# A change to a kernel

A Trainium2 kernel in Tile. Each change is traced through the code before it is run; then its result is given, and at the end why.

## The inputs

From the reference program:

~~~python
D_MODEL = 1024
BATCH = 1
SEQ = 256
DEPTH = 2
CHUNK = 64
N_MEM = 256
D_MIX = D_MODEL
D_GLA = D_MIX // 2
D_SGU = D_MIX - D_GLA
GLA_HEADS = 4
D_QK = D_GLA // 2
GLA_DK = D_QK // GLA_HEADS
GLA_DV = D_GLA // GLA_HEADS
GATE_RANK = 16
GATE_TEMP = 16.0
SGU_GROUPS = 4
SGU_BLOCK = 128
SGU_CH = D_SGU // SGU_GROUPS
XATTN_HEADS = 4
XATTN_DH = D_MODEL // XATTN_HEADS
N_EXPERTS = 16
N_EXPERT_GROUPS = 4
EXPERTS_PER_GROUP = N_EXPERTS // N_EXPERT_GROUPS
TOP_K = 2
D_EXPERT = D_MODEL // 2
DN_ALPHA = (2.0 * DEPTH) ** 0.25
DN_BETA = (8.0 * DEPTH) ** -0.25
LN_EPS = 1e-5
RMS_EPS = 1e-6
D_IN = 2 * D_QK + 2 * D_GLA + GATE_RANK + 2 * D_SGU
N_EVEN = (DEPTH + 1) // 2
N_ODD = DEPTH // 2
HEAD_DIM = 64
NEG = -1e30
BIG = 1e30
NORM_EPS = 1e-6
N_BUCKETS = 32
MAX_DISTANCE = 1024
N_BIAS_HEADS = 8
NSA_HEADS = 8
NSA_KV_HEADS = 2
NSA_GROUP = NSA_HEADS // NSA_KV_HEADS
CMP_LEN = 32
CMP_STRIDE = 16
CMP_HIDDEN = 256
SLC_BLOCK = 64
SLC_TOPN = 16
NSA_WINDOW = 512
NSA_QBLOCK = 128
def setup_inputs(seed=0):
    out = dict(first_inputs(seed))
    for name, value in second_inputs(seed + 1).items():
        if name != "x":
            out[name + "_2"] = value
    return out
def setup_inputs(seed=0):
    import zlib
    import numpy as np
    out = dict(_drawn_inputs(seed))
    spreads = {}
    factors = {'final_norm_2': 2.877,
     'norm_mix_2': 3.256,
     'nsa_pos_k_2': 8.0,
     'mla_q_norm_2': 6.135,
     'mla_kv_norm_2': 6.065,
     'swa_sinks_2': 8.0}
    for name, (base, spread) in spreads.items():
        noise = np.random.default_rng([zlib.crc32(name.encode()), seed]).standard_normal(out[name].shape)
        drawn = base * np.exp(spread * noise) if base else spread * noise
        out[name] = jnp.asarray(drawn.astype(out[name].dtype))
    for name, factor in factors.items():
        out[name] = (out[name] * factor).astype(out[name].dtype)
    return out
~~~

## The kernel

This version passes the check below. Parts that the changes do not touch are left out, as marked.

~~~python
import math
from contextlib import ExitStack
import numpy as np
import concourse.bass as bass
import concourse.tile as tile
from concourse import mybir
from concourse._compat import with_exitstack
FT = mybir.dt.float32
FR = mybir.dt.float32r
BF = mybir.dt.bfloat16
I32 = mybir.dt.int32
AF = mybir.ActivationFunctionType
OP = mybir.AluOpType
AX = mybir.AxisListType
PSUM = bass.MemoryType.PSUM
T = 256
D = 1024
NK = D // 128
E = 16
# ... lines 20 to 51 left out
def kernel_body(ctx: ExitStack, tc: tile.TileContext, a: dict, out: bass.AP, stop=None, skip=0):
    nc = tc.nc
    V, S, G, PE, SP = nc.vector, nc.scalar, nc.gpsimd, nc.tensor, nc.sync
# ... lines 55 to 63 left out
    def t2(name, shape, dt=FT):
        return act.tile(list(shape), dt, name=name, tag="t2", bufs=6)
    def t1(name, shape, dt=FT):
        return act.tile(list(shape), dt, name=name, tag="t1", bufs=6)
    def tiny(name, shape, dt=FT):
        return act.tile(list(shape), dt, name=name, tag="tiny", bufs=12)
    def acc(name, shape=(128, 512)):
        return psum.tile(list(shape), FT, name=name, tag="acc", bufs=4)
    def wk(name, shape=(128, 512)):
        return psum.tile(list(shape), FT, name=name, tag="wk", bufs=3)
    def ov(name, shape=(128, 512)):
        return psum.tile(list(shape), FT, name=name, tag="ov", bufs=1)
# ... lines 76 to 111 left out
        eng.tensor_tensor(lo, src, hi.bitcast(FT), op=OP.subtract)
# ... lines 113 to 122 left out
    def affine(dst, src, scale, bias, eng=None):
# ... lines 124 to 148 left out
    ident = ctile([128, 128], name="ident")
    V.tensor_scalar(ident, jp, 0.0, None, op0=OP.is_equal)
    identr = ctile([128, 128], FR, name="identr")
    V.tensor_copy(identr, ident)
    after = ctile([128, 128], name="after")
    V.tensor_scalar(after, jp, 0.0, None, op0=OP.is_lt)
    V.memset(after[64:128, 0:64], 0.0)
    before = ctile([128, 128], BF, name="before")
    V.tensor_scalar(before, jp, 0.0, None, op0=OP.is_gt)
    flip = ctile([128, 128], name="flip")
    G.iota(flip, pattern=[[1, 128]], base=-127, channel_multiplier=1, allow_small_or_imprecise_dtypes=True)
    V.tensor_scalar(flip, flip, 0.0, None, op0=OP.is_equal)
# ... lines 161 to 172 left out
    slots = ctile([128, 2, 64], name="slots")
    G.iota(slots, pattern=[[0, 2], [1, 64]], base=1, channel_multiplier=0,
           allow_small_or_imprecise_dtypes=True)
    tokid = ctile([128, 1], name="tokid")
    G.iota(tokid, pattern=[[0, 1]], base=0, channel_multiplier=1, allow_small_or_imprecise_dtypes=True)
    zerob = ctile([128, 128], BF, name="zerob")
# ... lines 179 to 190 left out
        for tt in range(2):
# ... lines 192 to 195 left out
        V.tensor_scalar(csn, csn, 1.0, None, op0=OP.add)
        V.reciprocal(csn, csn)
        V.tensor_tensor(cs, csn, col("c", 0, 8), op=OP.mult)
    def tables():
# ... lines 200 to 203 left out
        S.dma_start(rb, bass.AP(tensor=a["rbias"].tensor, offset=a["rbias"].offset, ap=[[0, 128], [E, 2], [1, E]]))
        oh = act.tile([33, 512], FT, name="onehot", tag="t2", bufs=6)
# ... lines 206 to 210 left out
        for n, w in zip(("w_router", "router_w"), raw):
            wr.append(ctile([128, NK, 2 * E], FR, name=n))
            split(wr[-1][:, :, 0:E], wr[-1][:, :, E:2 * E], w)
        vp = wk("vp", (128, 512))
        PE.matmul(vp[0:8, :], tb, oh, start=True, stop=True)
        vr = act.tile([8, 512], FT, name="vr", tag="t2", bufs=6)
        cp(vr, vp[0:8, :])
        S.dma_start(vd, vr)
    def rsqrt(v, n, pre, eps, name="rs"):
        m = tiny(name + "m", [128, n])
        V.tensor_scalar(m, v, pre, eps, op0=OP.mult, op1=OP.add)
        y = tiny(name, [128, n])
        V.tensor_scalar(y.bitcast(I32), m.bitcast(I32), 1, None, op0=OP.arith_shift_right)
        V.tensor_scalar(y.bitcast(I32), y.bitcast(I32), -1.0, 1597463007.0, op0=OP.mult, op1=OP.add)
        V.tensor_scalar(m, m, -0.5, None, op0=OP.mult)
        h = tiny(name + "h", [128, n])
        for _ in range(3):
# ... lines 228 to 235 left out
    def to_T(dst, zs, g, b):
        for q in range(4):
            p = acc("tp", (128, 2, T))
            t = t2("xf", [128, 2, T])
            for j in range(2):
                f = 2 * q + j
                for tt in range(2):
                    PE.transpose(p[:, j, tt * 128:(tt + 1) * 128], zs[tt][:, f * 128:(f + 1) * 128], ident)
# ... lines 244 to 247 left out
    def row_bcast(vec, name):
        t = act.tile([128, D], FT, name=name, tag="b4", bufs=4)
        for q in range(2):
            p = wk("bc", (128, 4, 128))
            for j in range(4):
                PE.transpose(p[:, j, :], vec[:, 4 * q + j:4 * q + j + 1].to_broadcast([128, 128]), ident)
# ... lines 254 to 256 left out
        for tt in range(2):
            SP.dma_start(out[0, tt * 128:(tt + 1) * 128, :], tiles[tt])
    def normalise(x, z, scale, bias, eng):
        for q in range(2):
            s = slice(q * 512, (q + 1) * 512)
            if eng == "S":
                S.activation(z[:, s], x[:, s], AF.Identity, bias=0.0 if bias is None else bias, scale=scale)
            elif bias is None:
                V.tensor_scalar(z[:, s], x[:, s], scale, None, op0=OP.mult)
            else:
                V.tensor_scalar(z[:, s], x[:, s], scale, bias, op0=OP.mult, op1=OP.add)
    def ln_norm(hps, alpha, resid):
        zs = []
        mv = tiny("mv", [128, 2, 2])
        for tt in range(2):
            z = act.tile([128, D], FT, name="z", tag="z", bufs=4)
            st = tiny("st", [128, 2, 6])
            for q in range(2):
                s = slice(q * 512, (q + 1) * 512)
# ... lines 276 to 280 left out
        nb = tiny("nb", [128, 2])
        V.scalar_tensor_tensor(nb, mv[:, :, 0], -1.0, rs, op0=OP.mult, op1=OP.mult)
        for tt in range(2):
# ... lines 284 to 294 left out
    def token_major(zs, l, i, eng=G):
        nonlocal xk
        rows = []
        for j in range(2):
            t = act.tile([128, D], FT, name="lnrow", tag="b4", bufs=4)
            src = a["ln_rows"]
            S.dma_start(t, bass.AP(tensor=src.tensor, offset=src.offset + ((3 * l + i) * 2 + j) * D, ap=[[0, 128], [1, D]]))
            rows.append(t)
        xk = []
        for tt in range(2):
            t = act.tile([128, D], FT, name="xtok", tag="xtok", bufs=2)
# ... lines 306 to 308 left out
    def three(out, lhs, rhs, first, last, **kw):
        for i, (x, y) in enumerate(((0, 0), (0, 1), (1, 0))):
            PE.matmul(out, lhs[x], rhs[y], start=first and i == 0, stop=last and i == 2, **kw)
    def out_proj(o, name, *idx):
        h = [[acc("h") for _ in range(2)] for _ in range(2)]
        for q in range(2):
            for k, wh, wl in cut(name, *idx, cuts=CUT512, i=q):
                for tt in range(2):
                    ts = slice(tt * 128, (tt + 1) * 128)
                    three(h[tt][q], (o[0][:, k, ts], o[1][:, k, ts]), (wh, wl), k == 0, k == NK - 1)
        return h
    def lane(name, shape=(128, 512)):
        turn[2] += 1
        return (wk if turn[2] % 4 else ov)(name, shape)
    def proj_T(w, blocks, src, emit, bank=lane):
        ps = [bank("pj", (128, 2, T)) for _ in range(0, len(blocks), 2)]
        for k, wh, wl in w:
            for j, c in enumerate(blocks):
                cs_ = slice(c, c + 128)
                three(ps[j // 2][:, j % 2, :], (wh[:, cs_], wl[:, cs_]), (src[0][:, k, :], src[1][:, k, :]),
                      k == 0 and j % 2 == 0, k == NK - 1, skip_group_check=True)
        for i, p in enumerate(ps):
            n = min(2, len(blocks) - 2 * i)
            emit(2 * i, n, p[:, :n, :])
    def to(dst, scale=None):
        def emit(j, n, p):
            if scale is None:
                cp(dst[:, j:j + n, :], p)
            else:
                S.activation(dst[:, j:j + n, :], p, AF.Copy, scale=scale)
        return emit
    def proj(w, c0, c1, src, name="pr", bank=lane):
        ps = [bank(name) for _ in range(2)]
        for k, wh, wl in w:
            for tt in range(2):
                ts = slice(tt * 128, (tt + 1) * 128)
                three(ps[tt][:, :c1 - c0], (src[0][:, k, ts], src[1][:, k, ts]), (wh[:, c0:c1], wl[:, c0:c1]),
                      k == 0, k == NK - 1)
        return ps
    def select_top2(p, weigh, name):
        n = 2 * E
        cmp = t1("cmp", [128, 2 * E * 4])
        eq = t1("eq", [128, 2 * E * 4])
        pe = p.rearrange("p t (g e) -> p (t g) e", e=4)
        a0 = pe[:, :, :, None].to_broadcast([128, 8, 4, 4])
        a1 = pe[:, :, None, :].to_broadcast([128, 8, 4, 4])
        c4 = cmp.rearrange("p (g e f) -> p g e f", e=4, f=4)
        e4 = eq.rearrange("p (g e f) -> p g e f", e=4, f=4)
        lo = lower4[:, None, :, :].to_broadcast([128, 8, 4, 4])
        V.tensor_tensor(c4, a1, a0, op=OP.is_gt)
        V.tensor_tensor(e4, a1, a0, op=OP.is_equal)
        V.tensor_tensor(e4, e4, lo, op=OP.mult)
        V.tensor_tensor(c4, c4, e4, op=OP.add)
        rank = tiny("rank", [128, n])
        V.tensor_reduce(rank, cmp.rearrange("p (g f) -> p g f", f=4), axis=AX.X, op=OP.add)
        sel = tiny("sel", [128, n])
        V.tensor_scalar(sel, rank, 2.0, None, op0=OP.is_lt)
        pf = p.rearrange("p t e -> p (t e)")
        sp = tiny("spv", [128, n])
        V.tensor_tensor(sp, sel, pf, op=OP.mult)
        gs = tiny("gs", [128, 8])
        V.tensor_reduce(gs, sp.rearrange("p (g f) -> p g f", f=4), axis=AX.X, op=OP.add)
        g3 = gs.rearrange("p (t g) -> p t g", g=4)
        b0 = g3[:, :, :, None].to_broadcast([128, 2, 4, 4])
        b1 = g3[:, :, None, :].to_broadcast([128, 2, 4, 4])
        gc = tiny("gc", [128, 32])
        ge = tiny("ge", [128, 32])
        gc4 = gc.rearrange("p (t g f) -> p t g f", g=4, f=4)
        ge4 = ge.rearrange("p (t g f) -> p t g f", g=4, f=4)
        lo2 = lower4[:, None, :, :].to_broadcast([128, 2, 4, 4])
        V.tensor_tensor(gc4, b1, b0, op=OP.is_gt)
        V.tensor_tensor(ge4, b1, b0, op=OP.is_equal)
        V.tensor_tensor(ge4, ge4, lo2, op=OP.mult)
        V.tensor_tensor(gc4, gc4, ge4, op=OP.add)
        gr = tiny("gr", [128, 8])
        V.tensor_reduce(gr, gc.rearrange("p (g f) -> p g f", f=4), axis=AX.X, op=OP.add)
        V.tensor_scalar(gr, gr, 1.0, None, op0=OP.is_lt)
        m = tiny("m", [128, 2, E])
        V.tensor_tensor(m.rearrange("p t (g e) -> p (t g) e", e=4), sel.rearrange("p (g e) -> p g e", e=4),
                        gr[:, :, None].to_broadcast([128, 8, 4]), op=OP.mult)
        gate = act.tile([128, 2, E], FT, name="gate", tag="gate", bufs=1)
        V.tensor_tensor(gate, m, weigh, op=OP.mult)
        sm = tiny("gsum", [128, 2])
        V.tensor_reduce(sm, gate, axis=AX.X, op=OP.add)
        V.reciprocal(sm, sm)
        V.tensor_tensor(gate, gate, sm[:, :, None].to_broadcast([128, 2, E]), op=OP.mult)
        return m, gate
    def moe(second, zs, hT, g, b, names, l, between=lambda: None):
        zh, zl = pair("yz", (128, 2, D))
        for tt in range(2):
            V.tensor_copy(zh[:, tt, :], zs[tt])
            G.tensor_tensor(zl[:, tt, :], zs[tt], zh[:, tt, :].bitcast(FT), op=OP.subtract)
        lt = wk("lt", (2 * E, T))
        for k in range(NK):
            for i in range(2):
                PE.matmul(lt, wr[int(second)][:, k, :], hT[i][:, k, :], start=k == 0 and i == 0,
                          stop=k == NK - 1 and i == 1)
        lts = t1("lts", [2 * E, T])
        V.tensor_copy(lts, lt)
        lg = wk("lg", (128, 2, E))
        for tt in range(2):
            PE.matmul(lg[:, tt, :], lts[:, tt * 128:(tt + 1) * 128], twice, start=True, stop=True)
        between()
        p = tiny("prob", [128, 2, E])
        if second:
            aff = tiny("aff", [128, 2, E])
            S.activation(aff, lg, AF.Exp, scale=-1.0)
            V.tensor_scalar(aff, aff, 1.0, None, op0=OP.add)
            V.reciprocal(aff, aff)
            V.tensor_tensor(p, aff, rb[:, 1:2, :].to_broadcast([128, 2, E]), op=OP.add)
            m, gate = select_top2(p, aff, "b")
        else:
            V.tensor_tensor(p, lg, rb[:, 0:1, :].to_broadcast([128, 2, E]), op=OP.add)
            mx = tiny("mx", [128, 2])
            V.tensor_reduce(mx, p, axis=AX.X, op=OP.max)
            V.tensor_tensor(p, p, mx[:, :, None].to_broadcast([128, 2, E]), op=OP.subtract)
# ... lines 425 to 427 left out
            V.tensor_tensor(p, p, mx[:, :, None].to_broadcast([128, 2, E]), op=OP.mult)
            m, gate = select_top2(p, p, "a")
        mb = act.tile([128, 2, E], BF, name="mb", tag="mb", bufs=1)
        V.tensor_copy(mb, m)
        pp = wk("pos", (128, 3, E))
# ... lines 433 to 436 left out
        PE.matmul(pp[:, 2, :], onesb, mb[:, 1, :], start=False, stop=True)
        posm = act.tile([128, 2, E], FT, name="posm", tag="posm", bufs=1)
        V.scalar_tensor_tensor(posm, pp[:, 0:2, :], 1.0, m, op0=OP.add, op1=OP.mult)
        cnt = act.tile([1, E], I32, name="cnt", tag="cnt", bufs=2)
        V.tensor_copy(cnt, pp[0:1, 2, :])
        y = [[acc("y") for _ in range(2)] for _ in range(2)]
        for tt in range(2):
            for c in range(2):
                PE.matmul(y[tt][c], zerob, zerob[:, None, :].to_broadcast([128, 4, 128]), start=True, stop=False, skip_group_check=True)
        def choose(e0, n, pos):
            sel = t2("sel", [128, 2, n * 64], FR)
            for tt in range(2):
                V.tensor_tensor(sel[:, tt, :].rearrange("p (e s) -> p e s", e=n),
                                slots[:, 0:1, :].to_broadcast([128, n, 64]),
                                pos[:, tt, e0:e0 + n, None].to_broadcast([128, n, 64]), op=OP.is_equal)
            return sel
        def gather(sel, xg, w, f0, bank):
            per = 512 // w
            ps = bank("xg", (128, per, w))
            for j in range(per):
                fs = slice((f0 + j) * 128, (f0 + j + 1) * 128)
                for i, z in enumerate((zh, zh, zl, zl)):
                    PE.matmul(ps[:, j, :], z[:, i % 2, fs], sel[:, i % 2, :], start=i == 0, stop=i == 3)
            turn[0] += 1
# ... lines 461 to 509 stand in the diff
                for i in range(2):
                    for c in range(2):
# ... lines 512 to 546 stand in the diff
            return act.tile([128, NK, 256], FT, name="xg", tag="xh" if i % 2 else "xl", bufs=1)
        xg = slots_of(0)
        for f0 in (0, 2):
            gather(sel, xg, 256, f0, wk)
# ... lines 551 to 557 stand in the diff
            ws = (expert(names[0], l, e), expert(names[1], l, e), expert(names[2], l, e, n=D))
            if i == 2 and e + 2 < E:
                nsel = choose(e + 2, 4, posm)
                nxg = slots_of(e // 4 + 1)
# ... lines 562 to 582 stand in the diff
        wa2 = act.tile([17, 256], FT, name="wa2", tag="wa2", bufs=1)
        S.dma_start(wa2, a["w_a2"][:, l])
        wsT = act.tile([128, 4, 128], FT, name="wsT", tag="wsT", bufs=1)
        S.dma_start(wsT, a["w_s"][:, l])
        V.memset(wsT[64:128, :, 0:64], 0.0)
        tm = t2("tm", [128, 4, 128])
        S.dma_start(tm.rearrange("p a b -> p (a b)"),
                    bass.AP(tensor=a["b_s"].tensor, offset=a["b_s"].offset + 512 * l, ap=[[0, 128], [1, 512]]))
        rw = acc("rw", (128, 4, 128))
        PE.matmul(rw.rearrange("p a b -> p (a b)"), onesf, wsT.rearrange("p g t -> p (g t)"),
                  start=True, stop=True)
        for gi in range(4):
            V.scalar_tensor_tensor(tm[:, gi, :], rw[:, gi, :], col(f"sgu_b{l}", gi), tm[:, gi, :],
                                   op0=OP.mult, op1=OP.add)
        yT = pair("y")
        def wi(i):
            return cut("w_in", l, cuts=IN_CUTS, i=i)
        kt = t2("kt", [128, 2, 256])
        at_ = t1("at", [128, 2, 16])
        for tt, p in enumerate(proj(wi(0), 0, 272, xT, "kp")):
            V.tensor_copy(at_[:, tt, :], p[:, 256:272])
            V.tensor_copy(kt[:, tt, :], p[:, :256])
        pa = acc("pal", (16, T))
        for tt in range(2):
            PE.transpose(pa[:, tt * 128:(tt + 1) * 128], at_[:, tt, :], ident)
        al = t1("al", [17, T])
# ... lines 609 to 611 left out
        for tt in range(2):
            PE.matmul(zp[:, tt, :], al[:, tt * 128:(tt + 1) * 128], wa2, start=True, stop=True)
        lg = t2("lgz", [128, 2, 256])
        S.activation(lg, zp, AF.Abs)
        S.activation(lg, lg, AF.Exp, scale=-1.0)
        S.activation(lg, lg, AF.Ln, bias=1.0)
        V.scalar_tensor_tensor(lg, zp, 0.0, lg, op0=OP.min, op1=OP.subtract)
        qT = t2("qT", [128, 2, T])
        proj_T(wi(1), (0, 128), xT, to(qT, 0.125))
        dp, db = acc("dp", (128, 2, 256)), acc("db", (128, 2, 4))
        for tt in range(2):
# ... lines 623 to 626 left out
        ex = t2("ex", [128, 2, 256])
        S.activation(ex, dp, AF.Exp, scale=1.0 / 16)
        eb = tiny("eb", [128, 2, 2, 2])
        S.activation(eb.rearrange("p t j c -> p t (j c)"), db, AF.Exp, scale=1.0 / 16)
        V.tensor_tensor(ex, kt, ex, op=OP.mult)
        kd = ex
        vt = b4("vt", [128, 2, 512])
        for tt, p in enumerate(proj(wi(2), 0, 512, xT, "vp")):
# ... lines 635 to 637 left out
        for c in range(4):
# ... lines 639 to 644 left out
            sn = t1("state", [128, 2, 128])
# ... lines 646 to 652 left out
            if c == 0:
                op = [acc("o", (128, 2, 2, 128)) for _ in range(2)]
# ... lines 655 to 662 left out
        vs = [t2("vs", [128, 4, 128]) for _ in range(2)]
        st6 = t1("st6", [128, 8, 6])
        mv = tiny("mv4", [128, 8, 2])
        for tt in range(2):
# ... lines 667 to 672 left out
        for tt in range(2):
            for gi in range(4):
                i = 4 * tt + gi
                V.tensor_scalar(vs[tt][:, gi, :], vs[tt][:, gi, :], mv[:, i, 0:1], rs[:, i:i + 1],
                                op0=OP.subtract, op1=OP.mult)
        rp = proj(wi(4), 0, 512, xT, "rp")
        for tt in range(2):
            mp = wk("mp", (128, 4, 128))
            for gi in range(4):
                PE.matmul(mp[:, gi, :], vs[tt][:, gi, :], wsT[:, gi, :], start=True, stop=True)
# ... lines 683 to 685 left out
        ss = tiny("ss", [128, 8])
        for tt in range(2):
            sq = t1("sq", [128, 128])
# ... lines 689 to 691 left out
        V.tensor_scalar(rs, rs, 0.5, None, op0=OP.mult)
        for tt in range(2):
            sr = t2("sr", [128, 512])
            S.activation(sr, rp[tt], AF.Tanh, scale=0.5)
            V.scalar_tensor_tensor(sr, sr, 1.0, rp[tt], op0=OP.add, op1=OP.mult)
            yg = t2("yg", [128, 4, 128])
# ... lines 698 to 700 left out
            tp = acc("ytp", (128, 4, 128))
            for h in range(4):
                PE.transpose(tp[:, h, :], yg[:, h, :], ident)
            for h in range(4):
                V.tensor_scalar(yg[:, h, :], tp[:, h, :], col(f"gla_g{l}", h), None, op0=OP.mult)
            ts = slice(tt * 128, (tt + 1) * 128)
# ... lines 707 to 710 left out
        for tt in range(2):
            ts = slice(tt * 128, (tt + 1) * 128)
# ... lines 713 to 721 left out
    def memory():
        memT = b8("memh", dt=FR), b8("meml", dt=FR)
        load_pair(*memT, a["memT"])
        return memT
    def mem_kv(l, kT=None):
# ... lines 727 to 730 left out
        vm = b8("vm", (128, 2, D))
# ... lines 732 to 740 left out
        fill()
        for q in range(2):
            for tt, p in enumerate(proj(cut("wv_x", l, cuts=CUT512, i=q), 0, 512, memT, "vmp")):
                cp(vm[:, tt, q * 512:(q + 1) * 512], p)
        return kT, vm
    def xattn(l, kT, vm):
        qT = []
        oT = pair("yx")
        def scores(h):
            ps = wk("s", (128, 2, T))
            for tt in range(2):
                for j in range(2):
                    PE.matmul(ps[:, tt, :], qT[2 * h + j][:, tt * 128:(tt + 1) * 128], kT[:, 2 * h + j, :],
                              start=j == 0, stop=j == 1)
            mx = tiny("mxx", [128, 2])
            V.tensor_reduce(mx, ps, axis=AX.X, op=OP.max)
            V.tensor_scalar(mx, mx, -1.0 / 16, None, op0=OP.mult)
            p = t2("p", [128, 2, T])
            sm = tiny("smx", [128, 2])
            for tt in range(2):
                S.activation(p[:, tt, :], ps[:, tt, :], AF.Exp, bias=mx[:, tt:tt + 1], scale=1.0 / 16,
# ... lines 762 to 766 left out
        def values(h, p):
            tp = wk("pt", (128, 2, T))
            for mt in range(2):
                for tt in range(2):
                    PE.transpose(tp[:, mt, tt * 128:(tt + 1) * 128], p[:, tt, mt * 128:(mt + 1) * 128], ident)
            pT = t2("pT", [128, 2, T])
            cp(pT, tp)
            po = wk("po", (128, 2, T))
# ... lines 775 to 779 left out
        ps = []
        for q in range(2):
# ... lines 782 to 784 left out
            ps += [scores(2 * q), scores(2 * q + 1)]
        for h in range(4):
            values(h, ps[h])
# ... lines 788 to 791 left out
    def ada_cut(l, n, pe):
        p = None
        if pe:
            p = ov("ap", (128, 128))
        else:
            s = act.tile([128, 512], FT, name="as", tag="as", bufs=1)
        for k0, t in units("ada_w", l, chunk=n * CW):
            for i in range(t.shape[1]):
                k = k0 + i
                ck = cs[:, k:k + 1]
                if pe:
                    for c in range(4):
                        PE.matmul(p[c * 32:(c + 1) * 32, :], ck.to_broadcast([128, 32]), t[:, i, c * 128:(c + 1) * 128],
                                  start=k == 0, stop=k == NK - 1)
# ... lines 806 to 809 left out
        if not pe:
            yield
            p = ov("ap", (128, 128))
# ... lines 813 to 817 left out
        p = ov("at", (128, 128))
        PE.transpose(p, r, ident)
# ... lines 820 to 826 left out
    def fill(n=1, pe=False):
        for _ in range(n):
            advance()
            while pe and cuts_open:
                advance()
            g = ada_cut(*cuts_left.pop(0), pe)
            next(g)
            cuts_open.append(g)
# ... lines 835 to 848 left out
        for tt in range(2):
# ... lines 850 to 859 left out
        for tt in range(2):
# ... lines 861 to 866 left out
        for tt in range(2):
# ... lines 868 to 892 left out
        S.dma_start(tabs, bass.AP(tensor=a["tabs"].tensor, offset=a["tabs"].offset, ap=[[0, 128], [33, 8], [1, 33]]))
# ... lines 894 to 897 left out
        for tt in range(2):
# ... lines 899 to 912 left out
    class Attend:
# ... lines 914 to 916 left out
        def scores(self):
# ... lines 918 to 921 left out
            for i, h in enumerate(heads):
                ps = wk("as")
# ... lines 924 to 947 left out
        def values(self):
            ss, sm = self.ss, self.sm
            for i, h in enumerate(self.heads):
                for tt, cs_ in PART:
                    V.tensor_scalar(ss[:, i, cs_], ss[:, i, cs_], sm[:, i, tt:tt + 1], None, op0=OP.mult)
                tp = wk("atp", (128, 3, 128))
# ... lines 954 to 956 left out
                pT = t2("apT", [128, 384])
                cp(pT, tp.rearrange("p a b -> p (a b)"))
                o = self.po(h)
                PE.matmul(o, self.vfun(h, 0), pT[:, 0:256], start=self.start, stop=False, skip_group_check=True)
                PE.matmul(o[:, 128:256], self.vfun(h, 1), pT[:, 256:384], start=False, stop=self.stop,
                          skip_group_check=True)
    def attend(jobs, ahead=2):
        wait = []
# ... lines 965 to 971 left out
    def half(t, h, *rest):
        s = (h % 2) * 64
        return t[(slice(s, s + 64),) + rest]
    def dup_copy(dst, ps):
        for kv in range(2):
            for c in range(2):
                cp(dst[c * 64:c * 64 + 64, kv, :], ps[kv * 64:kv * 64 + 64, :])
    def even_mixer(hT, vd):
        bc = act.tile([128, 2, 8, 15], FT, name="bc", tag="t1", bufs=6)
        bias = hankel(vd, bc)
        posk = act.tile([128, 2, 2, 16], FT, name="pos", tag="pos", bufs=1)
        S.dma_start(posk, a["nsa_pos"])
        cw2 = act.tile([128, 2, 2, 64], FT, name="cw2", tag="wsT", bufs=1)
# ... lines 985 to 988 left out
        win = [t2("win", [128, 16, 32]) for _ in range(2)]
        for w in win:
            V.memset(w[:, :, 30:32], 0.0)
        ksd, kwd = t2("ksd", [128, 2, T]), t2("kwd", [128, 2, T])
        def emit(j, n, p):
            for m in range(2):
# ... lines 995 to 997 left out
                for kv in range(2):
                    for par in range(2):
                        base = p[kv * 64:kv * 64 + 64, m, par:par + 1]
                        src = bass.AP(tensor=base.tensor, offset=base.offset,
                                      ap=[list(base.ap[0]), [2, 16], [16, 15]])
                        V.tensor_tensor(win[m][par * 64:par * 64 + 64, :, kv * 15:kv * 15 + 15], src,
                                        posk[par * 64:par * 64 + 64, m, par, :, None].to_broadcast([64, 16, 15]),
# ... lines 1005 to 1008 left out
        fill()
        cmpd = act.tile([128, 2, 15], FT, name="kcmp", tag="kcmp", bufs=1)
        vcmp = act.tile([15, 2, 64], FT, name="vcmp", tag="t1", bufs=6)
        for i, name in enumerate(("ck_w1", "cv_w1")):
# ... lines 1013 to 1017 left out
            part = t1("part", [128, 256])
# ... lines 1019 to 1038 left out
        fill()
        vsv, vwv = t1("vsv", [128, 2, 128]), t1("vwv", [128, 2, 128])
        gt = act.tile([128, 2, 8, 3], FT, name="gt", tag="gt", bufs=1)
        for tt, p in enumerate(proj(wi(2), 0, 280, hT, "vwp")):
            S.activation(gt[:, tt].rearrange("p h c -> p (h c)"), p[:, 256:280], AF.Exp, scale=-1.0)
            S.activation(vsv[:, tt, :], p[:, 0:128], AF.Copy)
            S.activation(vwv[:, tt, :], p[:, 128:256], AF.Copy)
        V.tensor_scalar(gt, gt, 1.0, None, op0=OP.add)
# ... lines 1047 to 1051 left out
        V.tensor_scalar(late, tokid, 30.5, None, op0=OP.is_gt)
        V.tensor_scalar(gc[:, :, 0], gc[:, :, 0], late, None, op0=OP.mult)
        oT = pair("ye")
        po = [acc("poA", (128, 2, T)) for _ in range(2)]
        def po_of(h):
            return po[h // 4][(h % 2) * 64:(h % 2) * 64 + 64, (h % 4) // 2, :]
        cps = [wk("cs", (128, 8, 16)) for _ in range(2)]
        for h in range(8):
            for tt in range(2):
                PE.matmul(cps[h % 2][:, (h // 2) * 2 + tt, 0:15], half(qa, h, h // 2, slice(tt * 128, tt * 128 + 128)),
                          half(cmpd, h, h // 4, slice(None)), start=True, stop=True)
        sc = t1("cmps", [128, 8, 2, 15])
# ... lines 1064 to 1066 left out
        cm = tiny("cmm", [128, 8, 2])
        V.tensor_reduce(cm, sc, axis=AX.X, op=OP.max)
        V.tensor_tensor(sc, sc, cm[:, :, :, None].to_broadcast([128, 8, 2, 15]), op=OP.subtract)
        S.activation(sc, sc, AF.Exp)
        V.tensor_reduce(cm, sc, axis=AX.X, op=OP.add)
        V.reciprocal(cm, cm)
        V.tensor_tensor(cm, cm, gc, op=OP.mult)
        V.tensor_tensor(sc, sc, cm[:, :, :, None].to_broadcast([128, 8, 2, 15]), op=OP.mult)
        for h0 in range(0, 8, 2):
            tp = wk("ctp", (15, 2, T))
            for i in range(2):
                for tt in range(2):
                    PE.transpose(tp[:, i, tt * 128:(tt + 1) * 128], sc[:, h0 + i, tt, :], ident)
            pT = t2("cpT", [15, 2, T])
            cp(pT, tp)
            for i in range(2):
                PE.matmul(po_of(h0 + i), vcmp[:, (h0 + i) // 4, :], pT[:, i, :], start=(h0 + i) % 4 < 2, stop=False,
                          skip_group_check=True)
        def branch(br, kd, vv):
            return [Attend([h0, h0 + 1], lambda h: [(half(qa, h, h // 2), half(kd, h, h // 4))],
                           lambda h, s: vv[:, s, (h // 4) * 64:(h // 4) * 64 + 64],
                           lambda h: bias[:, h, :],
                           lambda hs: gt[:, :, hs[0]:hs[-1] + 1, br].rearrange("p t h -> p h t"),
# ... lines 1090 to 1097 left out
        for tt, p in enumerate(proj(wi(5), 0, 512, hT, "vbp", acc)):
            cp(vb[:, tt, :], p)
        fill()
        po2 = [acc("poB", (128, 2, T)) for _ in range(2)]
# ... lines 1102 to 1108 left out
    def odd_mixer(hT, vd):
        bias = hankel(vd)
        near = act.tile([128, 128], FT, name="near", tag="t1", bufs=6)
        V.tensor_scalar(near, jp, 0.0, NEG, op0=OP.is_le, op1=OP.mult)
        V.tensor_tensor(bias[:, :, 0:128], bias[:, :, 0:128], near[:, None, :].to_broadcast([128, 8, 128]),
                        op=OP.add)
        rope = act.tile([128, 2, T], FT, name="rope", tag="t2", bufs=6)
# ... lines 1116 to 1120 left out
        cqT = t2("cqT", [128, 2, T])
        ckT = t1("ckT", [128, T])
        for tt, p in enumerate(proj(wi(0), 0, 384, hT, "cp")):
            r1 = rms_rows(p[:, 0:256], 256)
            r2 = rms_rows(p[:, 256:384], 128)
            cn = t2("cn", [128, 384])
            V.tensor_scalar(cn[:, 0:256], p[:, 0:256], r1, None, op0=OP.mult)
            V.tensor_scalar(cn[:, 256:384], p[:, 256:384], r2, None, op0=OP.mult)
            tp = wk("cnt", (128, 3, 128))
            for j in range(3):
                PE.transpose(tp[:, j, :], cn[:, j * 128:(j + 1) * 128], ident)
            ts = slice(tt * 128, tt * 128 + 128)
            for j in range(2):
                V.tensor_scalar(cqT[:, j, ts], tp[:, j, :], col("qn", j), None, op0=OP.mult)
            V.tensor_scalar(ckT[:, ts], tp[:, 2, :], col("kvn"), None, op0=OP.mult)
        fill()
        qd = b4("qd", [128, 4, T])
        proj_T(wi(1), (0, 128, 256, 384), hT, to(qd, 0.125))
        def rotate(dst, pa, pb):
            ta = t2("ra", [128, 2, T])
# ... lines 1141 to 1143 left out
        kr = t1("kr", [128, T])
        kdd = t2("kdd", [128, 2, T])
        def emit(j, n, p):
            ta = t2("ra", [64, 2, T])
# ... lines 1148 to 1153 left out
        vdv = t1("vdv", [128, 2, 128])
        for tt, p in enumerate(proj(wi(3), 0, 128, hT, "vdp")):
            cp(vdv[:, tt, :], p[:, :128])
        fill()
# ... lines 1158 to 1161 left out
        qr = t2("qr", [128, 2, T])
        for j0 in range(0, 4, 2):
            p = wk("qnp", (128, 2, T))
# ... lines 1165 to 1168 left out
            S.activation(qn[:, j0:j0 + 2, :], p, AF.Copy, scale=sc)
            p = wk("knp", (128, 2, T))
# ... lines 1171 to 1173 left out
        for j in range(2):
            pab = [wk("qrp", (128, 256)) for _ in range(2)]
# ... lines 1176 to 1180 left out
        V.tensor_scalar(qr, qr, sc, None, op0=OP.mult)
        vm = b4("vml", [128, 2, 512])
        for tt in range(2):
            p = wk("vmp")
            PE.matmul(p, ckT[:, tt * 128:(tt + 1) * 128], w[2][:, 512:1024], start=True, stop=True)
            cp(vm[:, tt, :], p)
        causal = act.tile([128, T], FT, name="causal", tag="t1", bufs=6)
        V.memset(causal[:, 0:128], 0.0)
        V.tensor_scalar(causal[:, 128:256], jp, 0.0, NEG, op0=OP.is_gt, op1=OP.mult)
        oT = pair("yo")
        fill()
        po = [acc("poC", (128, 2, T)) for _ in range(2)]
        attend([Attend([h0, h0 + 1], lambda h: [(qn[:, h, :], kn[:, h, :]), (half(qr, h, h // 2), half(kr, h))],
                       lambda h, s: vm[:, s, h * 128:(h + 1) * 128], lambda h: causal, None,
                       lambda h: po[h // 2][:, h % 2, :], True, True) for h0 in range(0, 4, 2)])
        for i in range(2):
            split(oT[0][:, 2 * i:2 * i + 2, :], oT[1][:, 2 * i:2 * i + 2, :], po[i], V)
        po2 = [acc("poD", (128, 2, T)) for _ in range(2)]
        attend([Attend([h0, h0 + 1], lambda h: [(half(qd, h, h // 2), half(kdd, h, h // 4))],
                       lambda h, s: vdv[:, s, (h // 4) * 64:(h // 4) * 64 + 64], lambda h: bias[:, h, :], None,
                       lambda h: po2[h // 4][(h % 2) * 64:(h % 2) * 64 + 64, (h % 4) // 2, :], True, True, pad=pad)
                for h0 in range(0, 8, 2)])
        for i in range(2):
            split(oT[0][:, 4 + 2 * i:6 + 2 * i, :], oT[1][:, 4 + 2 * i:6 + 2 * i, :], po2[i], V)
        return out_proj(oT, "od_w_out")
    def at(s, tiles=None):
        if stop == s:
            dump(tiles or xk)
        return stop == s
    if skip:
        setup()
        list(tables())
# ... lines 1213 to 1219 stand in the diff
        residual_ln(h, l, 0)
        if at(f"mix{l}"):
            return
        h = xattn(l, kT, vm)
        fill(2, True)
        zs = residual_ln(h, l, 1, late=True)
        if stop == f"xattn{l}":
            token_major(zs, l, 1)
        if at(f"xattn{l}"):
            return
        g, b = lncol(l, 1)
        def between():
            fill(2, True)
            token_major(zs, l, 1)
        y = moe(False, zs, xT, g, b, ("w_gate", "w_up", "w_down"), l, between)
        if l + 1 < DEPTH:
            memT, kT = memory(), keys()
            mem_k(l + 1, kT, 0, memT)
        residual_ln(y, l, 2, last=l == DEPTH - 1)
        if at(f"moe{l}"):
            return
    for l in range(DEPTH):
        if skip > 2 + l:
            fill(9)
            continue
        fill(2, True)
# ... lines 1246 to 1249 left out
        if l == 0:
            fill(2, True)
# ... lines 1252 to 1256 left out
        def between():
            nonlocal gB
            if l == 0:
                fill(2, True)
# ... lines 1261 to 1267 left out
    for tt in range(2):
        z = act.tile([128, D], FT, name="z", tag="z", bufs=4)
        for q in range(2):
            s = slice(q * 512, (q + 1) * 512)
# ... lines 1272 to 1297 left out
def _pads():
    o = np.zeros((128, 2, 2, 2, 33), np.float32)
    for i, w in enumerate((512, 128)):
# ... lines 1301 to 1306 left out
def layout(v):
# ... lines 1308 to 1310 left out
    o["x"] = x.reshape(2, 128, D)
    o["xT"] = _lay(x.T, [(0, T)]).reshape(128, NK, T)
    o["memT"] = _lay(v["mem"][0].T, [(0, T)]).reshape(128, NK, T)
# ... lines 1314 to 1322 left out
    o["w_router"] = _lay(v["w_router"], [(0, E)]).reshape(128, NK, E)
    o["router_w"] = _lay(v["router_w_2"], [(0, E)]).reshape(128, NK, E)
    o["rbias"] = np.stack([v["b_router"], v["router_b_2"]])
    for n, m in (("w_gate", "w_gate"), ("w_up", "w_up"), ("w_down", "w_down"),
# ... lines 1327 to 1329 left out
        o[n] = w.reshape(2, E, k, 128, w.shape[3]).transpose(0, 1, 3, 2, 4).reshape(2, E, 128, CW)
    o["ada_w"] = _lays(v["ada_w_2"], ADA_CUTS)
    w = v["ev_w_in_2"][0]
    at = np.cumsum([0, 512, 128, 128, 128, 128, 128, 128, 24, 512, 512, 512])
# ... lines 1334 to 1339 left out
    pos = [v[n][0].reshape(16, 2, 64).transpose(2, 1, 0) for n in ("nsa_pos_k_2", "nsa_pos_v_2")]
    pos = np.stack(pos, 1)
    o["nsa_pos"] = np.concatenate([pos, pos], 0)
# ... lines 1343 to 1373 left out
def build(arrays, stop=None, skip=0):
# ... lines 1375 to 1381 left out
    out = nc.dram_tensor("out_0_dram", [1, T, D], FT, kind="ExternalOutput").ap()
# ... lines 1383 to 1391 left out
~~~

## The check

Each version is built for the chip and then run in the instruction-level simulator with its race detector on. The run must end, and the outputs must be finite and agree with the reference within bounds. A version can fail by a data race, a semaphore race, a deadlock, NaN or inf, wrong values, a read of memory that it has not written, or a refusal by the build. The simulator fills memory that was never written with NaN and refuses most reads of bytes that still belong to an earlier tile. Tile gives a tile its slot at its first write; tiles of one tag take their slots in the order in which the code first writes them, while other ready work may be reordered; a deadlock over slots is found when the kernel is built.

## Change 1, to the kernel above

~~~diff
--- before.py
+++ after.py
@@ -461,49 +461,54 @@
             for j in range(per):
                 f = f0 + j
                 affine(xg[:, f, :], ps[:, j, :], g[:, f:f + 1], b[:, f:f + 1], "SV"[turn[0] % 2])
-        def front(hs, xs, ws, bank, half_way=lambda: None):
-            gu = bank("gu", (128, 2, 256))
+        def front(hs, xs, ws, bank, w=64, half_way=lambda: None):
+            n = 4 * w
+            gu = bank("gu", (128, 2, n))
             for i in range(2):
                 for k in range(NK):
-                    for c in range(2):
-                        PE.matmul(gu[c * 64:(c + 1) * 64, i, :], xs[:, k, :],
-                                  ws[i][k][:, c * 256:(c + 1) * 256], start=k == 0, stop=k == NK - 1)
+                    for c in range(128 // w):
+                        PE.matmul(gu[c * w:(c + 1) * w, i, :], xs[:, k, :], ws[i][k][:, c * n:(c + 1) * n],
+                                  start=k == 0, stop=k == NK - 1)
                     if i == 0 and k == 3:
                         half_way()
             S.activation(hs, gu[:, 0, :], AF.Silu)
             V.tensor_tensor(hs, hs, gu[:, 1, :], op=OP.mult)
-        def turned(hp, hs, bank):
-            tp = bank("ht", (128, 2, 128))
-            for j in range(2):
+        def turned(hp, hs, bank, w=64):
+            n = w // 32
+            tp = bank("ht", (128, n, 128))
+            for j in range(n):
                 PE.transpose(tp[:, j, :], hs[:, j * 128:(j + 1) * 128], ident)
             S.activation(hp, tp, AF.Copy)
-        def down(hp, wd, bank):
+        def down(hp, wd, bank, w=64):
+            m, n = w // 32, 8 * w
             dn = bank("dn")
+            if n < 512:
+                PE.matmul(dn, zerob, zerob[:, None, :].to_broadcast([128, 4, 128]), start=True, stop=False,
+                          skip_group_check=True)
             for k in range(4):
-                lhs = hp[:, k % 2, (k // 2) * 64:(k // 2) * 64 + 64]
-                for c in range(2):
-                    PE.matmul(dn[c * 64:(c + 1) * 64, :], lhs, wd[k][:, c * 512:(c + 1) * 512], start=k == 0,
-                              stop=k == 3)
+                lhs = hp[:, k % m, (k // m) * w:(k // m + 1) * w]
+                for c in range(128 // w):
+                    o = c * n % 512
+                    PE.matmul(dn[c * w:(c + 1) * w, o:o + n], lhs, wd[k][:, c * n:(c + 1) * n],
+                              start=k == 0 and n == 512, stop=k == 3, skip_group_check=n < 512)
             return dn
-        def slot_map(e):
-            one = t1("one", [128, 2, 128])
+        def slot_map(pos, e, w=64, bank=wk, room=None):
+            one, pt, wc = room or (t1("one", [128, 2, 128]), t1("pmap", [128, 2, 128], FR), tiny("wcol", [128, 1]))
             for tt in range(2):
-                V.tensor_scalar(one[:, tt, :], slots.rearrange("p a b -> p (a b)"), posm[:, tt, e:e + 1], None,
-                                op0=OP.is_equal)
-            tp = wk("pt", (128, 3, 128))
+                V.tensor_scalar(one[:, tt, :].rearrange("p (c s) -> p c s", s=w),
+                                slots[:, 0:1, 0:w].to_broadcast([128, 128 // w, w]), pos[tt], None, op0=OP.is_equal)
+            tp = bank("pt", (128, 3, 128))
             for tt in range(2):
                 PE.transpose(tp[:, tt, :], one[:, tt, :], ident)
             for tt in range(2):
                 PE.matmul(tp[:, 2, 0:1], one[:, tt, :], gate[:, tt, e:e + 1], start=tt == 0, stop=tt == 1)
-            pt = t1("pmap", [128, 2, 128], FR)
             V.tensor_copy(pt, tp[:, 0:2, :])
-            w = tiny("wcol", [128, 1])
-            V.tensor_copy(w, tp[:, 2, 0:1])
-            return pt, w
-        def finish(dn, w):
-            d = [t2("ds", [128, 512], FR) for _ in range(2)]
-            S.activation(d[0], dn, AF.Copy, scale=w)
-            V.scalar_tensor_tensor(d[1], dn, w, d[0].bitcast(FT), op0=OP.mult, op1=OP.subtract)
+            V.tensor_copy(wc, tp[:, 2, 0:1])
+            return pt, wc
+        def finish(dn, wc, d=None):
+            d = d or [t2("ds", [128, 512], FR) for _ in range(2)]
+            S.activation(d[0], dn, AF.Copy, scale=wc)
+            V.scalar_tensor_tensor(d[1], dn, wc, d[0].bitcast(FT), op0=OP.mult, op1=OP.subtract)
             return d
         def scatter(pt, d):
             for tt in range(2):
@@ -512,35 +517,33 @@
                         s = slice(c * 64, c * 64 + 64)
                         PE.matmul(y[tt][c], pt[s, tt, :], d[i][s, :], start=False, stop=False,
                                   skip_group_check=True)
-        ovx, ovy = (act.tile([128, D], FT, name="ovs", tag="z", bufs=4) for _ in range(2))
-        def overflow(e, j, ws):
-            xo = ovx[:, 0:512].rearrange("p (f s) -> p f s", f=NK)
-            pw = ovx[:, 512:768].rearrange("p (a b) -> p a b", a=2)
-            hs, hp = ovx[:, 768:1024], ovy[:, 0:256].rearrange("p (a b) -> p a b", a=2)
-            pt = ovy[:, 256:512].rearrange("p (a b) -> p a b", a=2)
-            ds = ovy[:, 512:1024]
+        ovd = act.tile([128, 2, 512], FR, name="ovd", tag="z", bufs=4)
+        ovm = (act.tile([128, 2, 128], FT, name="ovo", tag="as", bufs=1),
+               act.tile([128, 2, 128], FR, name="ovp", tag="wsT", bufs=1),
+               act.tile([128, 1], FT, name="ovw", tag="ovw", bufs=1))
+        LEVELS = ((64, 32), (96, 64), (160, 64), (224, 32))
+        def overflow(e, level, ws, xo, hs, hp):
+            base, w = LEVELS[level]
+            full = xo, hs, hp
+            xo, hs, hp = xo[:, :, 0:w], hs[:, 0:4 * w], hp[:, 0:w // 32, :]
+            pj = act.tile([128, 2], FT, name="posj", tag="posj", bufs=1)
+            V.tensor_scalar(pj, posm[:, :, e], -float(base), None, op0=OP.add)
             sel = act.tile([128, 2, 64], FR, name="selo", tag="selo", bufs=1)
-            pj = act.tile([128, 2], FT, name="posj", tag="posj", bufs=1)
-            V.tensor_scalar(pj, posm[:, :, e], -64.0 * j, None, op0=OP.add)
-            for tt in range(2):
-                V.tensor_scalar(sel[:, tt, :], slots[:, 0, :], pj[:, tt:tt + 1], None, op0=OP.is_equal)
-                V.tensor_scalar(pw[:, tt, :], slots.rearrange("p a b -> p (a b)"), pj[:, tt:tt + 1],
-                                gate[:, tt, e:e + 1], op0=OP.is_equal, op1=OP.mult)
-            gather(sel, xo, 64, 0, ov)
-            front(hs, xo, ws, ov)
-            turned(hp, hs, ov)
-            tp = ov("pto", (128, 2, 128))
-            for tt in range(2):
-                PE.transpose(tp[:, tt, :], pw[:, tt, :], ident)
-            V.tensor_copy(pt, tp)
-            S.activation(ds, down(hp, ws[2], ov), AF.Copy)
-            for tt in range(2):
-                for c in range(2):
-                    PE.matmul(y[tt][c], pt[c * 64:(c + 1) * 64, tt, :], ds[c * 64:(c + 1) * 64, :],
-                              start=False, stop=False, skip_group_check=True)
-            if j < 3:
-                with tc.If(counts[e] > 64 * (j + 1)):
-                    overflow(e, j + 1, ws)
+            V.tensor_tensor(sel[:, :, 0:w], slots[:, :, 0:w], pj[:, :, None].to_broadcast([128, 2, w]), op=OP.is_equal)
+            ps = ov("xo", (128, NK, w))
+            for f in range(NK):
+                for i, z in enumerate((zh, zh, zl, zl)):
+                    PE.matmul(ps[:, f, :], z[:, i % 2, f * 128:(f + 1) * 128], sel[:, i % 2, 0:w], start=i == 0,
+                              stop=i == 3)
+            V.tensor_tensor(xo, ps, g[:, 0:NK, None].to_broadcast([128, NK, w]), op=OP.mult)
+            V.tensor_tensor(xo, xo, b[:, 0:NK, None].to_broadcast([128, NK, w]), op=OP.add)
+            front(hs, xo, ws, ov, w)
+            pt, wc = slot_map([pj[:, tt:tt + 1] for tt in range(2)], e, w, ov, ovm)
+            turned(hp, hs, ov, w)
+            scatter(pt, finish(down(hp, ws[2], ov, w), wc, [ovd[:, i, :] for i in range(2)]))
+            if level < 3:
+                with tc.If(counts[e] > LEVELS[level + 1][0]):
+                    overflow(e, level + 1, ws, *full)
         counts = {}
         sel = choose(0, 4, posm)
         def slots_of(i):
@@ -551,7 +554,9 @@
         def rest():
             for f0 in (4, 6):
                 gather(sel, xg, 256, f0, wk)
-        maps = slot_map(0)
+        def mapped(e):
+            return slot_map([posm[:, tt, e:e + 1] for tt in range(2)], e)
+        maps = mapped(0)
         late, back_ = [], None
         for e in range(E):
             i = e % 4
@@ -562,21 +567,22 @@
                 for f0 in range(0, NK, 2):
                     late.append(lambda f0=f0, s_=nsel, x_=nxg: gather(s_, x_, 256, f0, wk))
             hs, hp = t1("hs", [128, 256]), t1("hp", [128, 2, 128])
-            front(hs, xg[:, :, i * 64:(i + 1) * 64], ws, wk, (lambda: None) if e else rest)
+            xs = xg[:, :, i * 64:(i + 1) * 64]
+            front(hs, xs, ws, wk, half_way=(lambda: None) if e else rest)
             if back_:
                 scatter(*back_)
             turned(hp, hs, wk)
             for _ in range(2):
                 if late:
                     late.pop(0)()
-            nmaps = slot_map(e + 1) if e + 1 < E else None
+            nmaps = mapped(e + 1) if e + 1 < E else None
             back_ = (maps[0], finish(down(hp, ws[2], wk), maps[1]))
             maps = nmaps
             if i == 3 and e + 1 < E:
                 sel, xg = nsel, nxg
             counts[e] = nc.values_load(cnt[0:1, e:e + 1], min_val=0, max_val=T)
             with tc.If(counts[e] > 64):
-                overflow(e, 1, ws)
+                overflow(e, 0, ws, xs, hs, hp)
         scatter(*back_)
         return y
     def first_mixer(l):
@@ -1213,7 +1219,7 @@
     kT = None
     for l in range(DEPTH):
         if skip > l:
-            fill(5 + 4 * l)
+            fill(5)
             continue
         h = first_mixer(l)
         kT, vm = mem_kv(l, kT)
~~~

### Trace

1. The diff, hunk by hunk.
- Hunk 1, `front`, `turned`, `down`: a width `w` (default 64). `gu` is (128,2,4w), `tp` has w//32 blocks, and outputs go to partition strips of `w`. For n<512, `down` first issues a zero matmul over the whole `dn` bank and uses `skip_group_check`.
- Hunk 1, `slot_map`, `finish`: these take `pos`, `w`, `bank`, and optional given tiles (`room`, `d`).
- Hunk 2: `ovx`, `ovy` are replaced by `ovd` (tag z), `ovm` (tags as, wsT, new ovw) and `LEVELS`. `overflow` reuses the main path's `xs`, `hs`, `hp` and calls the unchanged `scatter`.
- Hunk 3: a `mapped` wrapper.
- Hunk 4: `xs` is named and passed to `overflow(e, 0, ...)`.
- Hunk 5: `fill(5)` under `skip > l`.

2. Main path, w=64. `front`: n=256, c in 0..1, as before. `turned`: n=2. `down`: m=2, n=512, `o = c*512 % 512 = 0`, `start=k == 0 and n == 512` equals `k == 0`. `slot_map` reads `slots[:, 0:1, 0:64]` broadcast twice; the iota pattern `[[0, 2], [1, 64]]` makes both rows 1..64, so the values are unchanged. `one`, `pt`, `wc` are now declared together, but slots come at the first write, and the write order one, pt, wc is kept. The main path computes what it did.

3. Level coverage. Positions in `posm` are 1-based. Level 0 covers 65..96, level 1 97..160, level 2 161..224, level 3 225..256. The guards are 64, then `LEVELS[level + 1][0]` = 96, 160, 224. Each guard equals the base of the level that it opens, so 1..256 is covered without a gap. Tokens not routed to e have `posm` 0, so `pj` is negative and matches no slot.

4. Does level 0 run? T=256 tokens with top-2 give 512 assignments over 16 experts, a mean of 32. A count above 64 needs an expert at twice the mean. The drawing of the router weights is left out. A router skewed by a common component of the hidden states makes such a count plausible, and there are four calls of `moe` with 16 experts each. Previously the first overflow used width 64; now it uses width 32.

5. `front` at w=32. n=128, `gu` is (128,2,128), c in 0..3. Strip c (partitions 32c..32c+31) holds slot s and hidden columns 128c..128c+127; 4×128 = 512 = D_EXPERT. `xs[:, k, :]` is [128,32], so M=32 and outputs start at 0, 32, 64, 96, the column-tile positions that the Trainium skill's "TensorE: Matmul & The Clock Gate" names. Each `start` clears bits only in its own quadrant. Group i=0 ends before i=1 starts, and clearing bits leaves data. `hs[:, 0:128]` is fully written.

6. `turned` at w=32. n=1, and `hp[:, 0, :]` holds partition j, column 32c+s, for hidden index 128c+j. `down`: m=1, `lhs = hp[:, 0, 32k:32k+32]` is hidden block k, which matches `wd[k]`.

7. `down` layout at w=32. n=256, and `o = c*256 % 512` gives 0, 256, 0, 256.
- c=0: partitions 0–31, columns 0:256, output features 0:256.
- c=1: partitions 32–63, columns 256:512, features 256:512.
- c=2: partitions 64–95, columns 0:256, features 512:768.
- c=3: partitions 96–127, columns 256:512, features 768:1024.

The zero matmul with `start=True` writes all 128 partitions × 512 columns. By the Trainium skill's "PSUM — Partial Sum Buffer", a matmul write sets the bits of its columns, so later matmuls without start add onto zero. The unused half of each strip stays 0 and is written memory.

8. Does `scatter` with `s = slice(c * 64, c * 64 + 64)` suit this layout? `one` has four copies of slots 1..32, so `pt` row 32c'+s is the one-hot of slot s. For `y[tt][0]`, rows 0–31 supply columns 0:256 and rows 32–63 supply columns 256:512, with zeros elsewhere. `y[tt][1]` likewise gets features 512:1024. `wc` row 32c'+s is the gate of slot s. Empty slots get `wc` 0 and an all-zero `pt` row, with finite data, since `xo` there equals `b`. The sum is right.

9. The gather in `overflow`. `ps` is (128,8,w): 1 KiB or 2 KiB, within a bank. Groups f=0..7 run one after another. `z[:, i % 2]` pairs with `sel[:, i % 2, 0:w]`, and `slots[:, :, 0:w]` with `pj` broadcast gives the token tile on dim 1. Each `V.tensor_tensor` has at most one PSUM input. `g[:, 0:NK, None]` requires `g` to be an access pattern of at least 8 columns; `g[:, f:f + 1]` for f up to 7 shows that for the unchanged `gather`, and `lncol` is left out. A separate multiply and add differ from `affine` by one rounding only.

10. Reuse of `xs`, `hs`, `hp`. Is expert e's data still needed when overflow overwrites it? `front`, `turned`, `down`, `finish` for e are traced before the `tc.If`, so Tile sees write-after-read on those tiles. The pending `back_` holds `maps[0]` and the `ds` tiles, neither overwritten. At w=32, expert i's `xo` is columns 64i..64i+31 of `xg`; neighbours are untouched. `full` is taken before the slicing, so level 1 gets all 64 columns, 256 of `hs` and both blocks of `hp`. At e=3, `xg` is rebound to `nxg` after `xs` was formed, so `xs` still names the old tile; `nxg` has the other tag of xh/xl, and the next user of this tag is written at e=6. No slot cycle arises.

11. The `ov` tag, bufs=1, inside the block. The order is xo, gu, pt, ht, dn. xo is read by the multiply, gu by Silu and the multiply, pt by two copies, ht by the activation, dn by `finish`. Every reader depends only on earlier tiles, so each release precedes the next first write.

12. `ovm` tags. `ovo` (1 KiB) shares "as" (2 KiB) and `ovp` (1 KiB) shares "wsT" (2 KiB), so neither grows. Are earlier holders released? `wsT` and `cw2` are read in the mixers, before `moe`. The "as" tile `s` lives across a `yield` in `ada_cut` when `pe` is false. In the first stack `fill(2, True)` advances open cuts through `while pe and cuts_open`. The second stack's `between` lines are partly left out, as is `advance`, so an open non-PE cut there cannot be excluded. `ovd` is 4 KiB and takes one z slot where two were taken. `ovd`, `ovm` are first written inside a `tc.If`, and each is written there before it is read.

13. Dtypes. `ovp`, `ovd`, `selo` are FR and feed FR matmuls; `pt[s]` and `d[i][s]` start at the same partition. The two row halves write `y[tt][0]` and `y[tt][1]`, separate banks. `xo` and `hp` stay FT.

14. Hunk 5 runs only when `skip > l`; with the default `skip=0` it is not traced.

15. Weighing. No printed line yields a fault. The riskiest new access is `scatter` reading `dn`-derived rows in 64-row halves at w=32; the zero matmul under `if n < 512` closes it, with `o = c * n % 512` placing the halves. The remaining risks are a slot cycle on "as", resting on unseen lines, and a check on the skipped groups. The forecast is a pass.

Verdict before the run: it passes the check (chance of passing: 72 in 100).

### Result

The version passed the check.

## Why change 1 passed

A near version failed with a data race:

~~~text
PsumBankConflict: PSUM bank conflict (core 0): PE WRITE(y_27511) and the earlier PE WRITE(y_27511) both use PSUM bank 0, partitions 0-31, and nothing orders them: the earlier instruction is PE instruction #6715 and engine PE is only synchronized with PE instructions through #6714. PSUM collision: two Tensor Engine matmuls from different row tiles (stationary operands at SBUF partitions 0 and 32, tiling mode 32x128) write the same PSUM bank quadrant (partitions 0-127 and 0-127) without ordering. The PE array runs different row tiles of one tiling mode concurrently; on trn2 this is NRT error 1004 (PSUM_COLLISION) at 4 or more fp32 columns per matmul and silently wrong sums at 1-2 columns.
[cut]
~~~

From that version to this one:

~~~diff
--- before.py
+++ after.py
@@ -482,9 +482,14 @@
         def down(hp, wd, bank, w=64):
             m, n = w // 32, 8 * w
-            dn = bank("dn", (128, n))
+            dn = bank("dn")
+            if n < 512:
+                PE.matmul(dn, zerob, zerob[:, None, :].to_broadcast([128, 4, 128]), start=True, stop=False,
+                          skip_group_check=True)
             for k in range(4):
                 lhs = hp[:, k % m, (k // m) * w:(k // m + 1) * w]
                 for c in range(128 // w):
-                    PE.matmul(dn[c * w:(c + 1) * w, :], lhs, wd[k][:, c * n:(c + 1) * n], start=k == 0, stop=k == 3)
+                    o = c * n % 512
+                    PE.matmul(dn[c * w:(c + 1) * w, o:o + n], lhs, wd[k][:, c * n:(c + 1) * n],
+                              start=k == 0 and n == 512, stop=k == 3, skip_group_check=n < 512)
             return dn
         def slot_map(pos, e, w=64, bank=wk, room=None):
@@ -506,12 +511,10 @@
             V.scalar_tensor_tensor(d[1], dn, wc, d[0].bitcast(FT), op0=OP.mult, op1=OP.subtract)
             return d
-        def scatter(pt, d, w=64):
-            n = 8 * w
+        def scatter(pt, d):
             for tt in range(2):
                 for i in range(2):
-                    for c in range(128 // w):
-                        s = slice(c * w, (c + 1) * w)
-                        o = c * n % 512
-                        PE.matmul(y[tt][c * n // 512][:, o:o + n], pt[s, tt, :], d[i][s, :], start=False, stop=False,
+                    for c in range(2):
+                        s = slice(c * 64, c * 64 + 64)
+                        PE.matmul(y[tt][c], pt[s, tt, :], d[i][s, :], start=False, stop=False,
                                   skip_group_check=True)
         ovd = act.tile([128, 2, 512], FR, name="ovd", tag="z", bufs=4)
@@ -538,5 +541,5 @@
             pt, wc = slot_map([pj[:, tt:tt + 1] for tt in range(2)], e, w, ov, ovm)
             turned(hp, hs, ov, w)
-            scatter(pt, finish(down(hp, ws[2], ov, w), wc, [ovd[:, i, 0:8 * w] for i in range(2)]), w)
+            scatter(pt, finish(down(hp, ws[2], ov, w), wc, [ovd[:, i, :] for i in range(2)]))
             if level < 3:
                 with tc.If(counts[e] > LEVELS[level + 1][0]):
~~~

The weak place is `scatter` at `w` = 32, where `down` leaves four 32-partition strips. The rule is in the Trainium skill's "PSUM — Partial Sum Buffer": two TensorE writes from different row tiles of one tiling mode into one bank × quadrant collide, and PSUM is guarded by bank, not by address. The message agrees with that page.

The near version sliced `s = slice(c * w, (c + 1) * w)` and wrote `y[tt][c * n // 512][:, o:o + n]`. With n = 256, c = 0, 1, 2, 3 go to tiles 0, 0, 1, 1. So c = 0 and c = 1, stationary at partitions 0 and 32, write columns 0:256 and 256:512 of `y[tt][0]`. That fits the message's `y_27511`, "partitions 0 and 32, tiling mode 32x128", and is likely its pair.

This version keeps `s = slice(c * 64, c * 64 + 64)` with `y[tt][c]`, as the passing kernel does: each bank receives one row tile from `scatter`. `down` makes that sum right. The zero matmul under `if n < 512` fills `dn`, and `o = c * n % 512` puts the strips at columns 0, 256, 0, 256. Each 64-row contraction then adds one strip's values to the other's zeros. A run on the chip: not run.

The trace in hindsight. Step 13 decided it with "The two row halves write `y[tt][0]` and `y[tt][1]`, separate banks", and steps 7 and 8 closed the values. Step 15 named the right access but closed it on values, not on the row-tile rule. The pass settles both doubts of step 15: the build found no slot cycle on "as", and the check accepted the skipped groups. Step 4 guessed that level 0 runs; the near version's conflict arises only at `w` = 32, so it likely does. No result shows that levels 1 to 3 ran. Step 9 rested on the left-out `lncol` and `affine`, step 12 on the left-out `advance`.

To carry over. When a change narrows the partition slice of a matmul's stationary operand, list the row tile and the PSUM bank for each loop index. Two row tiles of one tiling mode must not write the same bank × quadrant unordered, even at disjoint columns.
